# Transformer block: gated linear attention, sparse softmax attention and expert routing

A Trainium2 kernel in Tile, and a series of changes to it. Each change is traced through the code, then its result is given.

The kernel divides a 92 KB per-partition SBUF tile `G` and a 64 KB tile `Q1` into views `V(kb, n)` and `Q(kb, n)`, and PSUM into tags `A`, `B` and `C` with two, three and one slots. Each tile of 128 rows of `x` is normalised, transposed on TensorE and kept as a high and a low part in `hnh` and `hnl`, so that `mm3` forms each product from three matmuls. A chunked linear attention then carries its state through small slots of `G`, softmax attention over selected keys walks the pairs `(i, hp)`, and `Moe` gathers, computes and scatters routed rows. Views of one tile that share bytes are ordered in the order of the code: a read waits for the earlier write, and a write waits for earlier reads and writes. A PSUM slot passes to the next tile of its tag once the last reader of the present one is done.

## The inputs

The reference program's inputs, by name, type and shape:

~~~text
x: float32 [1, 1024, 1024]
g_mix: float32 [1, 1024]
w_in: float32 [1, 1024, 5432]
w_alpha2: float32 [1, 16, 256]
b_alpha: float32 [1, 256]
g_gla: float32 [1, 128]
w_br_gla: float32 [1, 512, 1024]
g_q: float32 [1, 64]
g_k: float32 [1, 64]
rel_bias: float32 [32, 8]
w_br_att: float32 [1, 512, 1024]
w_out: float32 [1, 1024, 1024]
g_ffn: float32 [1, 1024]
w_rg: float32 [1, 1024, 4]
b_rg: float32 [1, 4]
w_re: float32 [1, 1024, 32]
b_re: float32 [1, 32]
w_gate: float32 [1, 32, 1024, 128]
w_up: float32 [1, 32, 1024, 128]
w_down: float32 [1, 32, 128, 1024]
~~~

## The kernel

This version passes the check below. Parts that the changes do not touch are left out, as marked.

~~~python
import math
from contextlib import ExitStack
import numpy as np
import concourse.bass as bass
import concourse.tile as tile
from concourse import mybir
from concourse.bass import ds
from concourse._compat import with_exitstack
F32 = mybir.dt.float32
F32R = mybir.dt.float32r
BF16 = mybir.dt.bfloat16
I32 = mybir.dt.int32
AF = mybir.ActivationFunctionType
ALU = mybir.AluOpType
AX = mybir.AxisListType
PSUM = bass.MemoryType.PSUM
DRAM = bass.MemoryType.DRAM
SCHED = mybir.DependencyInfo(mybir.DependencyClass.NoSync, mybir.DependencyReason.SCHED_ONLY)
SYNC = mybir.DependencyInfo(mybir.DependencyClass.Sync, mybir.DependencyReason.SCHED_ONLY)
P = 128
G_KB, Q1_KB, TOP_KB = 92, 64, 51.5
T = 1024
D = 1024
NT = T // P
KT = D // P
H = 8
EPS = 1e-6
NEG = -1e30
SENT = -3.0e38
R = 96
OOB = 1 << 20
NE = 32
NB = 10
SLOTS = (NB + 1) * R
C_QA, C_KA, C_VA, C_RA, C_ALR = 0, 256, 512, 1024, 1536
C_QB, C_KB, C_VB, C_QI, C_GA, C_GB = 1552, 2064, 2576, 3088, 3384, 4408
def _bucket(rel):
    n = np.abs(rel)
    nf = np.maximum(n, 1).astype(np.float32)
    large = 8 + (np.log(nf / np.float32(8)) / np.float32(math.log(16.0)) * np.float32(8)).astype(np.int32)
    large = np.minimum(large, 15)
    return np.where(rel > 0, 16, 0) + np.where(n < 8, n, large)
_COLS = [("ident", P), ("suf", P), ("lt", P), ("ones", P), ("cmask", P), ("ind2", 2), ("iota_e", NE),
         ("tok", NT), ("tie8", 8), ("tie4", 4), ("thr", NB), ("pid", 1)]
_OFF = {}
# ... lines 46 to 49 left out
C_W = _o
def _constants():
    c = np.zeros((P, C_W), np.float32)
    p = np.arange(P)
    def put(name, v):
        o, w = _OFF[name]
        c[:, o:o + w] = v
# ... lines 57 to 72 left out
    oh[:, 512 + NE * NB:] = np.tile(np.arange(NB) + 1, NE)[None, :]
# ... lines 74 to 79 left out
def block_kernel(ctx, tc, x, g_mix, w_in, w_alpha2, b_alpha, g_gla, w_br_gla, g_q, g_k, rel_bias, w_br_att,
# ... lines 81 to 86 left out
    sb = ctx.enter_context(tc.tile_pool(name="sb", bufs=1))
    psA = ctx.enter_context(tc.tile_pool(name="psA", bufs=2, space=PSUM))
    psB = ctx.enter_context(tc.tile_pool(name="psB", bufs=3, space=PSUM))
    psC = ctx.enter_context(tc.tile_pool(name="psC", bufs=1, space=PSUM))
    drp = ctx.enter_context(tc.tile_pool(name="drp", bufs=1, space=DRAM))
    G = sb.tile([P, G_KB * 256], F32, name="G")
    q1s = ctx.enter_context(ExitStack())
    Q1 = q1s.enter_context(tc.tile_pool(name="q1", bufs=1, reuse_waits="tile")).tile([P, Q1_KB * 256], F32R, name="Q1")
    def V(kb, n, dt=F32):
        o = int(kb * 256)
        assert o + n <= G_KB * 256
        a = G[:, o:o + n]
        return a if dt is F32 else a.bitcast(dt)
    def Q(kb, n):
        return Q1[:, int(kb * 256):int(kb * 256) + n]
    phase = ctx.enter_context(ExitStack())
    def new_phase(name):
        phase.close()
        return phase.enter_context(tc.tile_pool(name=name, bufs=1, reuse_waits="tile"))
    def dump(name, ap):
        if name in dbg:
            nc.sync.dma_start(dbg[name], ap)
    def bankA(name):
        return psA.tile([P, 2, 512], F32, tag="A", name=name)
    def bankB(name):
        return psB.tile([P, 512], F32, tag="B", name=name)
    def bankC(name):
        return psC.tile([P, 512], F32, tag="C", name=name)
    def f(ap):
        return ap.bitcast(F32)
    cc = V(0, C_W)
    gmix = V(81, 1024)
    xts = [V(o, 1024) for o in (39, 43, 12, 16, 20, 24)]
    def load_x(i, eng):
        eng.dma_start(xts[i % 6], x[i * P:(i + 1) * P, :])
    load_x(0, nc.sync)
    nc.sync.dma_start(gmix, g_mix.to_broadcast([P, D]))
    nc.sync.dma_start(cc, cst)
    def C(name):
        o, w = _OFF[name]
        return cc[:, o:o + w]
    ident = C("ident")
    co = [C_W]
    def small(n, dt=F32):
        o = co[0]
        co[0] += n
        assert co[0] <= 12 * 256, co[0]
        a = G[:, o:o + n]
        return a if dt is F32 else a.bitcast(dt)
    sm_i = {}
    def ring(name, n, bufs):
        if name not in sm_i:
            sm_i[name] = [[small(n) for _ in range(bufs)], 0]
        r = sm_i[name]
        r[1] += 1
        return r[0][(r[1] - 1) % bufs]
# ... lines 143 to 146 left out
    MAGIC = 0x5F3759DF
    def rsqrt(dst, ss, n, w):
        v, t, r = (ring(f"{k}_{w}", w, 2) for k in ("nv", "nt", "nr"))
        nc.vector.tensor_scalar(v, ss, 1.0 / n, EPS, op0=ALU.mult, op1=ALU.add)
        nc.vector.tensor_scalar(r.bitcast(I32), v.bitcast(I32), 1, None, op0=ALU.logical_shift_right)
        nc.vector.tensor_scalar(r.bitcast(I32), r.bitcast(I32), -1.0, float(MAGIC), op0=ALU.mult, op1=ALU.add)
        for k in range(3):
            nc.vector.tensor_mul(t, r, r)
            nc.vector.scalar_tensor_tensor(t, t, -0.5, v, op0=ALU.mult, op1=ALU.mult)
            nc.vector.scalar_tensor_tensor(dst if k == 2 else r, t, 1.5, r, op0=ALU.add, op1=ALU.mult)
    nc.scalar.preload_act_table_set("natural_log_exp_and_others")
    def rstd_of(dst, ss, n):
        nc.scalar.activation(dst, ss, AF.Ln, scale=1.0 / n, bias=epsc)
        nc.scalar.activation(dst, dst, AF.Exp, scale=-0.5)
    Q2t = new_phase("top1").tile([P, 32 * 256], F32R, name="Q2")
    side = ctx.enter_context(ExitStack())
    def new_side(name):
        side.close()
        return side.enter_context(tc.tile_pool(name=name, bufs=1, side="right", reuse_waits="tile"))
    def Q2(kb, n):
        return Q2t[:, int(kb * 256):int(kb * 256) + n]
    hnh = Q(0, 8192).rearrange("p (k t) -> p k t", k=KT)
    hnl = Q(32, 8192).rearrange("p (k t) -> p k t", k=KT)
    def wchunk(raw, hi, lo, kt, n, parts, eng=None):
        r3, hi, lo = (t.rearrange("p (k c) -> p k c", k=kt) for t in (raw, hi, lo))
        c0 = 0
        for src, w in parts:
            nc.sync.dma_start(r3[:, :, c0:c0 + w], src.rearrange("(k p) c -> p k c", p=P))
            c0 += w
        nc.scalar.activation(hi, r3, AF.Copy)
        (eng or nc.vector).tensor_sub(lo, r3, f(hi))
        return hi, lo
    def mm3(o, kt, lh, ll, rh, rl):
        seq = []
        for k in range(kt):
            seq += [(lh(k), rh(k)), (lh(k), rl(k)), (ll(k), rh(k))]
        for i, (a, b) in enumerate(seq):
            nc.tensor.matmul(o, a, b, start=(i == 0), stop=(i == len(seq) - 1))
    def tcproj(o, i, wh, wl, c0, n):
        s = slice(i * P, (i + 1) * P)
        mm3(o, KT, lambda k: hnh[:, k, s], lambda k: hnl[:, k, s],
            lambda k: wh[:, k, c0:c0 + n], lambda k: wl[:, k, c0:c0 + n])
    wslot = [0]
    def next_w(kt, n, parts):
        b = 16 * (wslot[0] % 2)
        wslot[0] += 1
        eng = nc.gpsimd if wslot[0] > 8 else None
        return wchunk(V(29, kt * n), Q2(b, kt * n), Q2(b + 8, kt * n), kt, n, parts, eng)
    IW = 312
    s1 = new_side("side1")
    KL = 5
    rawi, wih = (t.rearrange("p (k c) -> p k c", k=KT) for t in (V(29, KT * IW), Q2(0, KT * IW)))
    wils = [t.rearrange("p (k c) -> p k c", c=IW) for t in (Q2(9.75, KL * IW), s1.tile([P, (KT - KL) * IW], F32R, name="wil")[:, :])]
    for k0 in (0, 4):
        ks = slice(k0, k0 + 4)
        for c0, w, o in ((C_QI, 296, 0), (C_ALR, 16, 296)):
            nc.sync.dma_start(rawi[:, ks, o:o + w], w_in[:, c0:c0 + w].rearrange("(k p) c -> p k c", p=P)[:, ks])
        if k0 == 0:
            load_x(1, nc.sync)
    for i in range(2, 6):
        load_x(i, nc.sync)
    def split_wi(k0, k1):
        nc.scalar.activation(wih[:, k0:k1], rawi[:, k0:k1], AF.Copy)
        for m, (b0, b1) in enumerate(((k0, min(k1, KL)), (max(k0, KL), k1))):
            if b0 < b1:
                nc.vector.tensor_sub(wils[m][:, b0 - KL * m:b1 - KL * m], rawi[:, b0:b1], f(wih[:, b0:b1]))
    wslot[0] = 1
    wa = small(256)
    nc.sync.dma_start(wa[:16], w_alpha2[0])
    nc.sync.dma_start(wa[16:17], b_alpha)
    gq8, gk8, ggl = small(1), small(1), small(1)
    for hh in range(2):
        nc.sync.dma_start(gq8[64 * hh:64 * hh + 64], g_q.rearrange("a d -> d a"))
        nc.sync.dma_start(gk8[64 * hh:64 * hh + 64], g_k.rearrange("a d -> d a"))
    nc.sync.dma_start(ggl, g_gla.rearrange("a d -> d a"))
    nc.vector.tensor_scalar(gq8, gq8, 0.125, None, op0=ALU.mult)
    nc.vector.tensor_scalar(ggl, ggl, 0.5, None, op0=ALU.mult)
    wisc = small(NT * 8).rearrange("p (i h) -> p i h", i=NT)
    qir = V(59, 1536).rearrange("p (i c) -> p i c", i=NT - 2)
    kist = s1.tile([P, 1024], F32R, name="kist")[:, :]
    qst = [s1.tile([P, 1024], F32R, name=f"qs{j}") for j in range(2)]
    alrT = V(55, 1024)
    Et = V(65, 2048).rearrange("p (i c) -> p i c", i=NT)
    qT = V(73, 2048).rearrange("p (a t) -> p a t", a=2)
    dec = small(32).rearrange("p (a c) -> p a c", a=2)
    def norm_x(i):
        ts_ = slice(i * P, (i + 1) * P)
        xt = xts[i % 6]
        xs = V(47 + 4 * (i % 2), 1024)
        ss = ring("ss", 1, 2)
        nc.scalar.activation(xs, xt, AF.Square, accum_out=ss)
        rs = ring("rs", 1, 2)
        rstd_of(rs, ss, D)
        nc.vector.scalar_tensor_tensor(xs, xt, rs, gmix, op0=ALU.mult, op1=ALU.mult)
        if i < 2:
            load_x(i + 6, nc.gpsimd)
        pt = bankA(f"xT{i}")
        ptf = pt.rearrange("p a (b t) -> p (a b) t", b=4)
        for k in range(KT):
            nc.tensor.transpose(ptf[:, k, :], xs[:, k * P:(k + 1) * P], ident)
        if i == 0:
            split_wi(0, 4)
        nc.scalar.activation(hnh[:, :, ts_], ptf, AF.Copy)
        nc.vector.tensor_sub(hnl[:, :, ts_], ptf, f(hnh[:, :, ts_]))
    norm_x(0)
    split_wi(4, 8)
    norm_x(1)
    for i in range(NT):
        ts_ = slice(i * P, (i + 1) * P)
        if i + 2 < NT:
            norm_x(i + 2)
        pp = bankB(f"pidx{i}")
        mm3(pp[:, :IW], KT, lambda k: hnh[:, k, ts_], lambda k: hnl[:, k, ts_],
            lambda k: wih[:, k, :], lambda k: wils[k // KL][:, k % KL, :])
        if i >= 2:
            nc.scalar.activation(qir[:, i - 2, :], pp[:, :256], AF.Copy)
            nc.vector.tensor_scalar(wisc[:, i, :], pp[:, 288:296], 8 ** -0.5 * 32 ** -0.5, None, op0=ALU.mult)
        ka = ring("ka", 145, 2)
        nc.vector.tensor_copy(ka[:, 0:P].rearrange("p (j d) -> p j d", j=4),
                              pp[:, 256:288][:, None, :].to_broadcast([P, 4, 32]))
        nc.vector.tensor_copy(ka[:, P:P + 16], pp[:, 296:312])
        nc.gpsimd.memset(ka[:, P + 16:P + 17], 1.0)
        p2 = bankC(f"pka{i}")
        nc.tensor.transpose(p2[:, 0:P], ka[:, 0:P], ident)
        nc.tensor.transpose(p2[0:17, P:2 * P], ka[:, P:P + 17], ident)
        nc.vector.tensor_copy(kist[:, ts_], p2[:, 0:P])
        for j in (1, 3):
            q = slice(32 * j, 32 * j + 32)
            nc.vector.tensor_sub(kist[q, ts_], p2[q, 0:P], f(kist[q, ts_]))
        nc.vector.tensor_copy(alrT[:17, ts_], p2[0:17, P:2 * P])
# ... lines 277 to 297 left out
    for i in range(2, NT):
        W = (i + 1) * P
# ... lines 300 to 311 left out
        for h in range(H):
# ... lines 313 to 320 left out
            else:
                nc.vector.scalar_tensor_tensor(scv, rl, wisc[:, i, h:h + 1], scv, op0=ALU.mult, op1=ALU.add)
        nc.gpsimd.memset(sc[i][:64, W - 64:], NEG)
        dump(f"sc{i}", sc[i])
    if stop == "idx":
        return
    wh, wl = next_w(KT, 256, [(w_in[:, C_KA:C_KA + 256], 256)])
    for i in range(NT):
        pp = bankB(f"pk{i}")
        tcproj(pp[:, :256], i, wh, wl, 0, 256)
        nc.vector.tensor_mul(Et[:, i, :], pp[:, :256], Et[:, i, :])
    wh, wl = next_w(KT, 256, [(w_in[:, C_QA:C_QA + 256], 256)])
    for a in range(2):
        for th in range(2):
            pp = bankB(f"pqa{a}{th}")
            cs, t2 = slice(a * P, (a + 1) * P), slice(th * 512, th * 512 + 512)
            mm3(pp, KT, lambda k: wh[:, k, cs], lambda k: wl[:, k, cs], lambda k: hnh[:, k, t2], lambda k: hnl[:, k, t2])
            nc.scalar.activation(qT[:, a, t2], pp, AF.Copy, scale=0.125)
    vo = V(39, 4096).rearrange("p (i c) -> p i c", i=NT)
    sns = [V(55 + j, 256) for j in range(4)]
    nc.gpsimd.memset(sns[3], 0.0)
    us, osss = {}, {}
    def keys_values(i):
        pu = bankA(f"pu{i}")[:, :, :256].rearrange("p s (a d) -> p s a d", a=2)
        for s in range(2):
            r64 = slice(64 * s, 64 * s + 64)
            for h in range(4):
                a, hh = divmod(h, 2)
                nc.tensor.matmul(pu[64 * hh:64 * hh + 64, s, a, :], Et[r64, i, h * 64:(h + 1) * 64],
                                 vo[r64, i, h * P:(h + 1) * P], start=True, stop=True)
        us[i] = V((63, 90)[i % 2], 512).rearrange("p (s a d) -> p s a d", s=2, a=2)
        nc.scalar.activation(us[i], pu, AF.Copy)
        for s in range(2):
            c = 2 * i + s
            for a in range(2):
                da = slice(a * P, (a + 1) * P)
                nc.vector.scalar_tensor_tensor(sns[c % 4][:, da], sns[(c + 3) % 4][:, da], dec[:, a, c:c + 1], us[i][:, s, a, :],
                                               op0=ALU.mult, op1=ALU.add)
    def queries(i):
        po = bankA(f"po{i}")
        pov = po[:, :, :256].rearrange("p b (a d) -> p a b d", a=2)
        for s in range(2):
            c = 2 * i + s
            for h in range(4):
                a, hh = divmod(h, 2)
                d64 = slice(64 * hh, 64 * hh + 64)
                nc.tensor.matmul(po[64 * s:64 * s + 64, hh, a * P:(a + 1) * P], qT[d64, a, c * 64:(c + 1) * 64],
                                 sns[c % 4][d64, a * P:(a + 1) * P], start=True, stop=True)
        if i % 4 == 0:
            osss[0] = ring("oss", 16, 2).rearrange("p (i h) -> p i h", i=4)
        oss = osss[0]
        for h in range(4):
            a, hh = divmod(h, 2)
            jk = V(81 + 0.5 * (4 * (i % 2) + h), P)
            nc.scalar.activation(jk, po[:, hh, a * P:(a + 1) * P], AF.Square, accum_out=oss[:, i % 4, h:h + 1])
        nc.scalar.activation(vo[:, i, :].rearrange("p (a b d) -> p a b d", a=2, b=2), pov, AF.Copy)
        if i % 4 == 3:
            rs = ring("rs16", 16, 2)
            rsqrt(rs, oss.rearrange("p i h -> p (i h)"), 128, 16)
            for j in range(4):
                v4 = vo[:, i - 3 + j, :].rearrange("p (h d) -> p h d", h=4)
                nc.vector.tensor_mul(v4, v4, rs[:, 4 * j:4 * j + 4, None].to_broadcast([P, 4, P]))
    for a in range(2):
        wh, wl = next_w(KT, 256, [(w_in[:, C_VA + 256 * a:C_VA + 256 * a + 256], 256)])
        for i in range(NT):
            pp = bankB(f"pv{a}{i}")
            tcproj(pp[:, :256], i, wh, wl, 0, 256)
            nc.scalar.activation(vo[:, i, a * 256:(a + 1) * 256], pp[:, :256], AF.Copy)
            if a == 1:
                if i >= 1 + 1:
                    queries(i - 1 - 1)
                if i >= 1:
                    keys_values(i - 1)
    for i in range(NT, NT + 1 + 1):
        if i == NT:
            keys_values(i - 1)
        queries(i - 1 - 1)
    oTd = drp.tile([512, T], F32, name="oTd")
    def to_T(i):
        pt = bankC(f"poT{i}").rearrange("p (h t) -> p h t", h=4)
        for h in range(4):
            nc.tensor.transpose(pt[:, h, :], vo[:, i, h * P:(h + 1) * P], ident)
        ot = V(59 + 2 * (i % 2), 512).rearrange("p (h t) -> p h t", h=4)
        nc.scalar.activation(ot, pt, AF.Copy, scale=ggl)
        nc.sync.dma_start(oTd.rearrange("(h d) t -> d h t", h=4)[:, :, i * P:(i + 1) * P], ot)
    nr = 0
    for a in range(2):
        wh, wl = next_w(KT, 256, [(w_in[:, C_RA + 256 * a:C_RA + 256 * a + 256], 256)])
        for i in range(NT):
            pp = bankB(f"pra{a}{i}")
            tcproj(pp[:, :256], i, wh, wl, 0, 256)
            th = V(85 + nr % 2, 256)
            t2 = V(87 + nr % 2, 256)
            nr += 1
            nc.scalar.activation(th, pp[:, :256], AF.Tanh, scale=0.5)
            nc.scalar.activation(t2, pp[:, :256], AF.Copy)
            nc.vector.scalar_tensor_tensor(t2, th, 1.0, t2, op0=ALU.add, op1=ALU.mult)
            vv = vo[:, i, a * 256:(a + 1) * 256]
            nc.gpsimd.tensor_mul(vv, vv, t2)
            if a == 1 and i >= 2:
                to_T(i - 2)
    for i in range(NT - 2, NT):
        to_T(i)
    dump("oT", oTd.rearrange("(h d) t -> d h t", h=4))
    if stop == "gla":
        return
# ... lines 427 to 429 left out
    nc.sync.dma_start(ohs[:32], onehot[:32, :384])
    pl = bankC("plut")
    nc.tensor.matmul(pl[:8, :384], rb[:32, :8], ohs[:32, :384], start=True, stop=True)
    lut = V(90.5, 384)
    nc.vector.tensor_copy(lut[:8], pl[:8, :384])
    lutd = drp.tile([8, 384], F32, name="lutd")
    nc.sync.dma_start(lutd, lut[:8])
    s2 = new_side("side2")
    Tb = s2.tile([P, 2048], F32, name="Tb").rearrange("p (h s) -> p h s", h=H)
    rb2 = s2.tile([P, 1024], F32, name="rbc")[:, :]
    rbct = [rb2[:, :512], rb2[:, 512:]]
    sm7 = s2.tile([P, 7 * 256], F32, name="sm7")[:, :]
    sm0 = bands = [sm7[:, 256 * j:256 * j + 256] for j in range(7)]
    gd = [drp.tile([D, T], F32, name=f"gd{g}") for g in range(2)]
    ng = 0
    for g, c0 in ((0, C_GA), (1, C_GB)):
        for c4 in range(4):
# ... lines 447 to 461 left out
            for a in range(2):
                pg = bankA(f"pg{g}{c4}{a}")
                cs = slice(a * P, (a + 1) * P)
                for th in range(2):
                    t2 = slice(th * 512, th * 512 + 512)
                    mm3(pg[:, th, :], KT, lambda k: wh[:, k, cs], lambda k: wl[:, k, cs],
                        lambda k: hnh[:, k, t2], lambda k: hnl[:, k, t2])
                tg = V((81, 85, 59)[ng % 3], 1024)
                ng += 1
                nc.scalar.activation(tg, pg.rearrange("p a b -> p (a b)"), AF.Tanh, scale=0.5)
                nc.sync.dma_start(gd[g][(2 * c4 + a) * P:(2 * c4 + a + 1) * P, :], tg)
    kf = V(55, 4096).rearrange("p (i c) -> p i c", i=NT)
    qf = V(71, 4096).rearrange("p (i c) -> p i c", i=NT)
    vf = V(39, 4096).rearrange("p (i c) -> p i c", i=NT)
    kst = Q(0, 8192).rearrange("p (h t) -> p h t", h=H)
    qhh, qlo = ([hnl[:, :, (2 * j + m) * P:(2 * j + m + 1) * P] for j in range(2)] * 4 for m in range(2))
    PTt = [V(29, 1024), V(33, 1024), V(87, 512), V(89, 512)]
    atf = kf.rearrange("p i (a t) -> p i a t", a=4)
    lohi = (slice(0, 64), slice(64, P))
    def prep(i):
        ts_ = slice(i * P, (i + 1) * P)
        for src, g8, isk in ((kf, gk8, True), (qf, gq8, False)):
            pk = bankB(f"p{'k' if isk else 'q'}T{i}").rearrange("p (a t) -> p a t", a=4)
            for a in range(4):
                nc.tensor.transpose(pk[:, a, :], src[:, i, a * P:(a + 1) * P], ident)
            for j, r in enumerate(lohi):
                if isk:
                    hi, hi2, lo = kst[:64, j::2, ts_], None, kst[64:, j::2, ts_]
                else:
                    hi, hi2, lo = qhh[i][:64, j::2, :], qhh[i][64:, j::2, :], qlo[i][:64, j::2, :]
                nc.scalar.activation(hi, pk[r], AF.Copy, scale=g8[r])
                if hi2 is not None:
                    nc.scalar.activation(hi2, pk[r], AF.Copy, scale=g8[r])
                nc.vector.scalar_tensor_tensor(lo, pk[r], g8[:64], f(hi), op0=ALU.mult, op1=ALU.subtract)
    cnt = {"sm": 0, "sm0": 0, "band": 2, "pt": 0}
    def nxt(name, tiles):
        cnt[name] += 1
        return tiles[(cnt[name] - 1) % len(tiles)]
    rs8s, sms, pavs, pLs = {}, {}, {}, {}
    def logits(i, h):
        W = (i + 1) * P
        nb = min(W, 256)
        n1 = W - nb
        pieces = {640: [(0, 0, 384), (1, 384, 256)]}.get(W, [(0, 0, min(W, 512))] + ([(1, 512, W - 512)] if W > 512 else []))
        band = Tb[:, h, 256 - nb:]
        if i >= 2:
            band = nxt("band", bands)
            nc.gpsimd.tensor_tensor(band, Tb[:, h, :], sc[i][:, n1:], op=ALU.add)
        if W > 512:
            pS = bankA(f"pL{i}_{h}")
        else:
            if h % 2 == 0:
                pLs[i] = bankA(f"pL{i}_{h}")
            pS = pLs[i][:, h % 2:, :]
        for (b, n0, n) in pieces:
            nc.tensor.matmul(pS[:, b, :n], qhh[i][:, h, :], kst[:, h, n0:n0 + n], start=True, stop=False)
            nc.tensor.matmul(pS[:, b, :n], qlo[i][:64, h, :], kst[:64, h, n0:n0 + n], start=False, stop=True)
        sf = pS.rearrange("p a b -> p (a b)")
        sm = nxt("sm", smt) if i > 1 else nxt("sm0", sm0)
        sms[i, h] = sm
        nm = ring("nm", 2, 4)
        b0 = 512 if W == 640 else n1
        if n1:
            nc.vector.tensor_tensor_reduce(out=sm[:, :n1], in0=sf[:, :n1], in1=sc[i][:, :n1], scale=-1.0, scalar=bigc,
                                           op0=ALU.add, op1=ALU.min, accum_out=nm[:, 0:1])
        nc.vector.tensor_tensor_reduce(out=sm[:, n1:W], in0=sf[:, b0:b0 + nb], in1=band, scale=-1.0,
                                       scalar=nm[:, 0:1] if n1 else bigc, op0=ALU.add, op1=ALU.min,
                                       accum_out=nm[:, 1:2])
        if i not in rs8s:
            rs8s[i] = ring("rs8", 8, 2)
        nc.scalar.activation(sm[:, :W], sm[:, :W], AF.Exp, scale=-1.0, bias=nm[:, 1:2], accum_out=rs8s[i][:, h:h + 1])
    def ptrans(i, h):
        PT = nxt("pt", PTt).rearrange("p (b t) -> p b t", t=P)
        sm = sms.pop((i, h))
        for b0 in range(0, i + 1, 4):
            n = min(4, i + 1 - b0)
            pt = bankB(f"pPT{i}_{h}_{b0}").rearrange("p (b t) -> p b t", b=4)
            for b in range(n):
                nc.tensor.transpose(pt[:, b, :], sm[:, (b0 + b) * P:(b0 + b + 1) * P], ident)
            if (b0 // 4 + h) % 2:
                nc.scalar.activation(PT[:, b0:b0 + n, :], pt[:, :n, :], AF.Copy)
            else:
                nc.vector.tensor_copy(PT[:, b0:b0 + n, :], pt[:, :n, :])
        return PT
    def values(i, hp, PTs):
        if hp == 0:
            pavs[i] = bankC(f"pav{i}").rearrange("p (a t) -> p a t", a=4)
        for b in range(i + 1):
            for hh in range(2):
                h = 2 * hp + hh
                nc.tensor.matmul(pavs[i][64 * hh:64 * hh + 64, hp, :], vf[:, b, h * 64:(h + 1) * 64], PTs[hh][:, b, :],
                                 start=(b == 0), stop=(b == i))
        if hp < 3:
            return
        at = atf[:, i]
        nc.scalar.activation(at, pavs[i], AF.Copy)
        rec = ring("rec8", 8, 2)
        nc.vector.reciprocal(rec, rs8s[i])
        rbc = rbct[i % 2]
        nc.vector.tensor_copy(rbc.rearrange("p (h d) -> p h d", h=H), rec[:, :, None].to_broadcast([P, H, 64]))
        prb = bankB(f"prb{i}").rearrange("p (a t) -> p a t", a=4)
        for a in range(4):
            nc.tensor.transpose(prb[:, a, :], rbc[:, a * P:(a + 1) * P], ident)
        nc.vector.tensor_mul(at, at, prb)
    pairs = [(i, hp) for i in range(NT) for hp in range(4)]
    steps, late = 0, []
    def step():
        nonlocal steps
        i, hp = pairs[steps]
        steps += 1
        PTs = []
        for hh in range(2):
            if steps < len(pairs):
                i2, hp2 = pairs[steps]
                logits(i2, 2 * hp2 + hh)
            PTs.append(ptrans(i, 2 * hp + hh))
        if late:
            values(*late.pop())
        late.append((i, hp, PTs))
        if hp == 1 and 1 <= i < NT - 1:
            prep(i + 1)
    nj = 0
    for dst, c0 in ((kf, C_KB), (qf, C_QB)):
        for a in range(2):
            wh, wl = next_w(KT, 256, [(w_in[:, c0 + 256 * a:c0 + 256 * a + 256], 256)])
            for i in range(NT):
                pp = bankB(f"pqkv{c0}_{a}_{i}")
                tcproj(pp[:, :256], i, wh, wl, 0, 256)
                dd = dst[:, i, a * 256:(a + 1) * 256]
                if i == 0:
                    qss = ring("qss", 32, 2).rearrange("p (i h) -> p i h", i=NT)
                nc.scalar.activation(dd, pp[:, :256], AF.Copy)
                for h in range(4):
                    jk = V(87 + nj % 4, 64)
                    nj += 1
                    nc.scalar.activation(jk, dd[:, 64 * h:64 * h + 64], AF.Square, accum_out=qss[:, i, h:h + 1])
            rs = ring("rs32", 32, 2)
            rsqrt(rs, qss.rearrange("p i h -> p (i h)"), 64, 32)
            d4 = dst[:, :, a * 256:(a + 1) * 256].rearrange("p i (h d) -> p i h d", h=4)
            nc.vector.tensor_mul(d4, d4, rs.rearrange("p (i h) -> p i h", i=NT)[:, :, :, None].to_broadcast([P, NT, 4, 64]))
    wv = [next_w(KT, 256, [(w_in[:, C_VB + 256 * a:C_VB + 256 * a + 256], 256)]) for a in range(2)]
    for m, (a, i) in enumerate((a, i) for g in ((0, 1, 2), (3, 4), (5, 6), (7,)) for a in range(2) for i in g):
        pp = bankB(f"pv{i}_{a}")
        tcproj(pp[:, :256], i, *wv[a], 0, 256)
        nc.scalar.activation(vf[:, i, a * 256:(a + 1) * 256], pp[:, :256], AF.Copy)
        if m == 7:
            prep(0)
        if m == 8:
            prep(1)
            logits(0, 0)
            logits(0, 1)
        if 9 <= m:
# ... lines 614 to 617 left out
    for i in range(2, NT):
        for r in range(32):
            m8 = ring("m8", 8, 2)
            nc.vector.max(out=m8, in_=sc[i])
            nc.vector.match_replace(out=sc[i], in_to_replace=m8, in_values=sc[i], imm_value=SENT)
        nc.vector.tensor_scalar(sc[i], sc[i], SENT, NEG, op0=ALU.not_equal, op1=ALU.mult)
        dump(f"mk{i}", sc[i])
    if stop == "sel":
        return
    p3 = new_phase("top2")
    smt = [p3.tile([P, 1024], F32, name=f"sm{j}")[:, :] for j in range(6)]
    cnt["pt"] = 2
    PTt[2:] = [V(87, 1024)] + [p3.tile([P, 1024], F32, name=f"PT{j}")[:, :] for j in range(2)]
    while steps < len(pairs):
        step()
    values(*late.pop())
    for i in range(NT):
        dump(f"at{i}", atf[:, i])
    if stop == "att":
# ... lines 637 to 639 left out
    wbt = [p4.tile([P, 2048], F32R, name=f"wb{j}") for j in range(2)]
    atht = p4.tile([P, 4096], F32R, name="ath")
    atlt = p4.tile([P, 4096], F32R, name="atl")
    oTh = hnl[:, :, 512:].rearrange("p (h a) t -> p h a t", a=2)
    oTl, ath, atl = (t.rearrange("p (h a t) -> p h a t", h=4, a=2) for t in (Q(0, 4096), atht, atlt))
    for h in range(4):
        o4 = V(71 + 4 * h, 1024).rearrange("p (a t) -> p a t", a=2)
        nc.sync.dma_start(o4, oTd[h * P:(h + 1) * P, :].rearrange("d (a t) -> d a t", a=2))
        nc.scalar.activation(oTh[:, h], o4, AF.Copy)
        nc.vector.tensor_sub(oTl[:, h], o4, f(oTh[:, h]))
    woh, wol = ([Q(o, 4096).rearrange("p (k c) -> p k c", k=KT) for o in oo] for oo in ((16, 0), (32, 48)))
# ... lines 651 to 691 left out
    xp = ctx.enter_context(tc.tile_pool(name="xp", bufs=1, side="right", reuse_waits="tile"))
    raws = [(t[:, :2048], t[:, 2048:]) for t in [xp.tile([P, 3072], F32, name="rawx")]]
    p5s = ctx.enter_context(ExitStack())
    p5 = p5s.enter_context(tc.tile_pool(name="top4", bufs=1, side="right", reuse_waits="tile"))
    mh, ml = ([p5.tile([P, 1024], F32R, name=f"{n}{j}").rearrange("p (k t) -> p k t", k=KT) for j in range(2)] for n in ("mh", "ml"))
    x1t = [p5.tile([P, 1024], F32, name=f"x1{j}")[:, :] for j in range(3)]
    h2t = [V(53, 1024), p5.tile([P, 1024], F32, name="h2b")[:, :]]
    hTt = p5.tile([P, 1024], F32, name="hT")
    tab = drp.tile([SLOTS * NE, 2], I32, name="tab")
# ... lines 701 to 717 left out
    h2d = drp.tile([T, D], F32, name="h2d")
    moe = Moe(nc, tc, V, C, bankA, bankB, bankC, drp, h2d, out, lg, tab, onehot, w_gate, w_up, w_down, ident, raws)
    def split_mix(i):
        nc.scalar.activation(mh[i % 2], mxt[i], AF.Copy)
        nc.vector.tensor_sub(ml[i % 2], mxt[i], f(mh[i % 2]))
        nc.sync.dma_start(x1t[i % 3], x[i * P:(i + 1) * P, :])
    pws = {}
    def project(i, hf):
        if hf == 0:
            pws[i] = bankA(f"pw{i}")
        mm3(pws[i][:, hf, :], KT, lambda k: mh[i % 2][:, k, :], lambda k: ml[i % 2][:, k, :],
            lambda k: woh[hf][:, k, :], lambda k: wol[hf][:, k, :])
    def norm_route(i):
# ... lines 731 to 753 left out
        nc.vector.scalar_tensor_tensor(lg[:, i, :], plg[:, :36], rs, br, op0=ALU.mult, op1=ALU.add)
        def rows(late=None):
            q = nc.vector.scalar_tensor_tensor(h2, x1, rs, gffn, op0=ALU.mult, op1=ALU.mult)
            if late:
                after(q, late)
            nc.gpsimd.dma_start(h2d[ts_, :], h2)
        return rows
    def after(late, early):
        tc.add_manual_dep(late.ins, early.ins.name, SCHED, reason="order of issue")
# ... lines 763 to 779 left out
    vp = phase.enter_context(tc.tile_pool(name="vp", bufs=1, reuse_waits="tile"))
# ... lines 781 to 788 left out
    vp2 = p5s.enter_context(tc.tile_pool(name="vp2", bufs=1, side="right", reuse_waits="tile"))
# ... lines 790 to 793 left out
class Moe:
    def __init__(self, nc, tc, V, C, bankA, bankB, bankC, drp, h2d, out, lg, tab, onehot, w_gate, w_up, w_down, ident, raws):
        for k, v in list(locals().items()):
            if k != "self":
# ... lines 798 to 810 left out
    def keep(self, m):
        a = self.V(self.ko / 256, m)
        self.ko += m
        assert self.ko <= 20.75 * 256
        return a
    def load(self, j, wg=None, wu=None, wd=None, late=None):
# ... lines 817 to 823 left out
        if late:
            self.tc.add_manual_dep(q.ins, late.ins.name, SYNC, reason="the tokens' rows come first")
# ... lines 826 to 828 left out
    def route(self, i0, i1, early=None):
# ... lines 830 to 834 left out
        def big(*shape):
            m = int(np.prod(shape))
            a = V(bo[0] / 256, m)
            bo[0] += m
            assert bo[0] <= end
            if len(shape) == 1:
                return a
            names = "abcd"[:len(shape)]
            return a.rearrange(f"p ({' '.join(names)}) -> p {' '.join(names)}",
                               **{names[j]: shape[j] for j in range(len(shape))})
        def bc(ap, shape):
            return ap.to_broadcast(shape)
# ... lines 847 to 849 left out
        def first_max(dst, src, tie, w, m):
            nc.vector.tensor_reduce(m, src, axis=AX.X, op=ALU.max)
            nc.vector.tensor_tensor(dst, src, bc(m[:, :, None], [P, n, w]), op=ALU.is_equal)
            nc.vector.tensor_mul(dst, dst, bc(tie[:, None, :], [P, n, w]))
            nc.vector.tensor_reduce(tt, dst, axis=AX.X, op=ALU.max)
            nc.vector.tensor_tensor(dst, dst, bc(tt[:, :, None], [P, n, w]), op=ALU.is_equal)
# ... lines 856 to 873 left out
        for i in range(n):
            s = slice(i * NE, (i + 1) * NE)
            q = nc.tensor.matmul(pp[:, s], C("lt"), cnf[:, i, :], start=True, stop=False)
            if early:
                self.tc.add_manual_dep(q.ins, early.ins.name, SCHED, reason="order of issue")
# ... lines 879 to 910 left out
    def finish_routing(self, dump):
# ... lines 912 to 917 left out
        def big(m):
            o[0] += m
            assert o[0] <= 18.5 * 256
            return V(o[0] / 256 - m / 256, m)
# ... lines 922 to 939 left out
        lstd = self.drp.tile([P, 4], I32, name="lstd")
# ... lines 941 to 944 left out
    def begin(self, vp):
        n0 = len(self.raws)
        self.raws += [(t[:, :2048], t[:, 2048:]) for t in [vp.tile([P, 3072], F32, name=f"raw{j}") for j in range(3)]]
        for j in range(n0, len(self.raws)):
            self.load(j)
        self.XG = [vp.tile([P, 1024], F32, name=f"xg{j}")[:, :] for j in range(4)]
        for t in self.XG:
            self.nc.gpsimd.memset(t, 0.0)
    def run(self, vp, stop):
        nc, tc, V, ident = self.nc, self.tc, self.V, self.ident
        NR, XG = len(self.raws), self.XG
        AC = [V(o, 1024) for o in (68, 72, 53, 12)][:4]
        HD = [V(57 + 1.5 * j, 384) for j in range(2)]
        WG, XT = ([[vp.tile([P, m], F32R, name=f"{nm}{j}{q}")[:, :] for q in "hl"] for j in range(2)]
                  for nm, m in (("wg", 2048), ("xt", KT * R)))
        def split(j, raw, late=False):
            hi, lo = WG[j % 2]
            for n in range(2):
                s = slice(1024 * n, 1024 * n + 1024)
                nc.scalar.activation(hi[:, s], raw[0][:, s], AF.Copy)
                q = nc.vector.tensor_sub(lo[:, s], raw[0][:, s], hi[:, s].bitcast(F32))
                if late:
                    tc.add_manual_dep(q.ins, self.routed.ins.name, SCHED, reason="routing first")
        def mm3(o, pairs):
            seq = [q for (lh, ll), (rh, rl) in pairs for q in ((lh, rh), (lh, rl), (ll, rh))]
            for i, (a, b) in enumerate(seq):
                nc.tensor.matmul(o, a, b, start=(i == 0), stop=(i == len(seq) - 1))
        done = {}
        def gather_x(j, idx):
            return nc.gpsimd.indirect_dma_start(out=XG[j % 4][:R], out_offset=None, in_=self.h2d,
                                         in_offset=bass.IndirectOffsetOnAxis(ap=idx, axis=0),
                                         bounds_check=T - 1, oob_is_err=False)
        def xpose(j):
            pt = self.bankA(f"pxg{j}").rearrange("p a (b t) -> p (a b) t", b=4)
            xg = XG[j % 4]
            for k in range(KT):
                nc.tensor.transpose(pt[:, k, :R], xg[:R, k * P:(k + 1) * P], ident[:R, :R])
            xh, xl = (t.rearrange("p (k t) -> p k t", k=KT) for t in XT[j % 2])
            nc.scalar.activation(xh, pt[:, :, :R], AF.Copy)
            nc.vector.tensor_sub(xl, pt[:, :, :R], xh.bitcast(F32))
        def gate_up(j):
            w = [t.rearrange("p (k c) -> p k c", k=KT) for t in WG[j % 2]]
            x = [t.rearrange("p (k t) -> p k t", k=KT) for t in XT[j % 2]]
            pg = self.bankB(f"pgu{j}")
            mm3(pg[:R, :256], [([t[:, k, :] for t in x], [t[:, k, :] for t in w]) for k in range(KT)])
            th, hd = HD[j % 2][:, 0:P], HD[j % 2][:, P:2 * P]
            nc.scalar.activation(th[:R], pg[:R, :P], AF.Tanh, scale=0.5)
            nc.vector.scalar_tensor_tensor(hd[:R], th[:R], 1.0, pg[:R, :P], op0=ALU.add, op1=ALU.mult)
            nc.vector.tensor_mul(hd[:R], hd[:R], pg[:R, P:256])
        def hid_T(j):
            hd, hT = HD[j % 2][:, P:2 * P], HD[j % 2][:, 2 * P:3 * P]
            ph = self.bankC(f"phd{j}")
            nc.tensor.transpose(ph[:, :R], hd[:R], ident[:R, :R])
            nc.scalar.activation(hT[:, :R], ph[:, :R], AF.Copy)
        def down(j, raw, wgt):
            hT = HD[j % 2][:, 2 * P:3 * P]
            for half in range(2):
                py = self.bankB(f"py{j}{half}")
                s = slice(512 * half, 512 * half + 512)
                nc.tensor.matmul(py[:R], hT[:, :R], raw[1][:, s], start=True, stop=True)
                av = AC[j % 4][:R, s]
                if half:
                    nc.scalar.activation(av, py[:R], AF.Copy, scale=wgt)
                else:
                    nc.vector.tensor_scalar(av, py[:R], wgt, None, op0=ALU.mult)
        def scatter(j, idx):
            return nc.gpsimd.indirect_dma_start(out=self.out, out_offset=bass.IndirectOffsetOnAxis(ap=idx, axis=0),
                                                in_=AC[j % 4][:R], in_offset=None, bounds_check=T - 1, oob_is_err=False,
                                                compute_op=ALU.add)
        def apart(a, g):
            for q in range(4):
                if q != g:
                    for b in done.get(q, []):
                        tc.declare_no_dep(a.ins, b.ins, reason="tokens of another group")
            done.setdefault(g, []).append(a)
# ... lines 1020 to 1063 left out
_INS = ['x', 'g_mix', 'w_in', 'w_alpha2', 'b_alpha', 'g_gla', 'w_br_gla', 'g_q', 'g_k', 'rel_bias', 'w_br_att', 'w_out',
        'g_ffn', 'w_rg', 'b_rg', 'w_re', 'b_re', 'w_gate', 'w_up', 'w_down']
_OUTS = [((1, 1024, 1024), 'float32')]
def kernel(**inputs):
# ... lines 1068 to 1075 left out
    for name, a in feeds:
        arrays[f"in_{name}_dram"] = a
        args.append(nc.dram_tensor(f"in_{name}_dram", a.shape, _mybir.dt.from_np(a.dtype), kind="ExternalInput").ap())
    for i, (shape, dtype) in enumerate(_OUTS):
        dt = _mybir.dt.from_np(np.dtype(dtype))
        args.append(nc.dram_tensor(f"out_{i}_dram", shape, dt, kind="ExternalOutput").ap())
# ... lines 1082 to 1087 left out
~~~

## The check

Each version is built for the chip and then run in the instruction-level simulator with its race detector on. The run must end, and the outputs must be finite and agree with the reference within bounds. A version can fail by a data race (a PSUM bank conflict among them), a semaphore race, a deadlock, NaN or inf, wrong values, a read of memory that it has not written, or a refusal by the build. The simulator fills memory that was never written with NaN and refuses most reads of bytes that still belong to an earlier tile. Tile gives a tile its slot at its first write; tiles of one tag take their slots in the order in which the code first writes them, while other ready work may be reordered; a deadlock over slots is found when the kernel is built.

## Change 1, to the kernel above

~~~diff
--- before.py
+++ after.py
@@ -352,10 +352,9 @@
         nc.scalar.activation(us[i], pu, AF.Copy)
         for s in range(2):
             c = 2 * i + s
-            for a in range(2):
-                da = slice(a * P, (a + 1) * P)
-                nc.vector.scalar_tensor_tensor(sns[c % 4][:, da], sns[(c + 3) % 4][:, da], dec[:, a, c:c + 1], us[i][:, s, a, :],
-                                               op0=ALU.mult, op1=ALU.add)
+            new, old = (sns[m % 4].rearrange("p (a d) -> p a d", a=2) for m in (c, c + 3))
+            nc.gpsimd.tensor_mul(new, old, dec[:, :, c:c + 1].to_broadcast([P, 2, P]))
+            nc.gpsimd.tensor_add(new, new, us[i][:, s])
     def queries(i):
         po = bankA(f"po{i}")
         pov = po[:, :, :256].rearrange("p b (a d) -> p a b d", a=2)
@@ -413,14 +412,16 @@
             t2 = V(87 + nr % 2, 256)
             nr += 1
             nc.scalar.activation(th, pp[:, :256], AF.Tanh, scale=0.5)
-            nc.scalar.activation(t2, pp[:, :256], AF.Copy)
-            nc.vector.scalar_tensor_tensor(t2, th, 1.0, t2, op0=ALU.add, op1=ALU.mult)
+            nc.vector.scalar_tensor_tensor(t2, th, 1.0, pp[:, :256], op0=ALU.add, op1=ALU.mult)
             vv = vo[:, i, a * 256:(a + 1) * 256]
-            nc.gpsimd.tensor_mul(vv, vv, t2)
-            if a == 1 and i >= 2:
-                to_T(i - 2)
-    for i in range(NT - 2, NT):
-        to_T(i)
+            nc.vector.tensor_mul(vv, vv, t2)
+            if a == 1:
+                pt = bankC(f"poT{i}").rearrange("p (h t) -> p h t", h=4)
+                for h in range(4):
+                    nc.tensor.transpose(pt[:, h, :], vo[:, i, h * P:(h + 1) * P], ident)
+                ot = V(59 + 2 * (i % 2), 512).rearrange("p (h t) -> p h t", h=4)
+                nc.scalar.activation(ot, pt, AF.Copy, scale=ggl)
+                nc.sync.dma_start(oTd.rearrange("(h d) t -> d h t", h=4)[:, :, i * P:(i + 1) * P], ot)
     dump("oT", oTd.rearrange("(h d) t -> d h t", h=4))
     if stop == "gla":
         return
~~~

The change moves the state update in `keys_values` to two `nc.gpsimd` instructions, lets the gating read `pp` directly and multiply on `nc.vector`, and transposes each `vo` tile without delay. Two things are to be checked: whether `sns[c % 4]` holds the same state as before when `queries` reads it, and whether every transpose into `poT` reads `vo[:, i]` after its gating in both halves.

For chunk `c`, `tensor_mul` writes `old` times `dec[:, :, c:c + 1]` into both 128-column halves of `new`, and `tensor_add` adds `us[i][:, s]`: the same recurrence. Chunk 0 takes `old` from the zeroed `sns[3]`. All operands lie in SBUF, which matters because the Trainium skill's page "PSUM — Partial Sum Buffer" bars GpSimd from PSUM. In trip `i`, `queries(i - 1 - 1)` reads chunks 2i-4 and 2i-3, the newest two; `keys_values(i)` overwrites their slots one trip later and waits for the matmuls. In the tail, `keys_values(7)` fills slots 2 and 3, `queries(6)` reads 0 and 1, `queries(7)` reads 2 and 3.

The pass `a == 0` gates columns 0 to 255 of all eight tiles. The pass `a == 1` gates columns 256 to 511 of tile `i` directly before its four transposes, which read those bytes and wait. `t2` has `pp` as its only PSUM input. The single `C` slot frees after the copy into `ot`, which needs nothing later, and `ot` alternates between KB 59 and 61.

Verdict: it passes the check.

Result: the version passed the check.

## Change 2, to the kernel above

~~~diff
--- before.py
+++ after.py
@@ -387,14 +387,14 @@
             tcproj(pp[:, :256], i, wh, wl, 0, 256)
             nc.scalar.activation(vo[:, i, a * 256:(a + 1) * 256], pp[:, :256], AF.Copy)
             if a == 1:
-                if i >= 1 + 1:
-                    queries(i - 1 - 1)
+                if i >= 2 + 1:
+                    queries(i - 2 - 1)
                 if i >= 1:
                     keys_values(i - 1)
-    for i in range(NT, NT + 1 + 1):
+    for i in range(NT, NT + 2 + 1):
         if i == NT:
             keys_values(i - 1)
-        queries(i - 1 - 1)
+        queries(i - 2 - 1)
     oTd = drp.tile([512, T], F32, name="oTd")
     def to_T(i):
         pt = bankC(f"poT{i}").rearrange("p (h t) -> p h t", h=4)
~~~

The change makes `queries` run one tile further behind `keys_values`, in the loop over `vo` and in the tail after it. Two things are to be checked: whether the two `bankA` slots are still released in time for each `pu` and `po`, and whether `sns[c % 4]` still holds the state of chunk `c` at every `queries` call, tail included.

`pu` and `po` share the two slots of tag `A`. Each `pu` is read by one ScalarE copy into `us[i]`, each `po` by four `AF.Square` activations and one copy into `vo`. None of these reads needs a later tile of the tag, so every slot comes free and no circle arises.

Chunk `c` lives in `sns[c % 4]` until chunk `c + 4` overwrites it. In the loop, `queries(i - 2 - 1)` reads chunks 2i-6 and 2i-5. `keys_values(i - 1)`, which writes chunks 2i-2 and 2i-1 into the same two slots, stands after it, so tiles 0 to 4 get their own states.

The tail has the opposite order. At `i == NT`, with `NT` equal to 8, `keys_values(7)` comes first and writes chunks 14 and 15 into `sns[2]` and `sns[3]`. `queries(5)` follows and needs chunks 10 and 11, whose slots are also 2 and 3. Its matmuls wait for the new writes and multiply `qT` by states four chunks too late. The accesses are ordered, so there is no race, but rows 640 to 767 are wrong.

Verdict: it gives wrong values.

Result: the version gave wrong values.

~~~text
output 0 (1, 1024, 1024): relative error 3.154e-01 (under 2e-2 is asked for); farthest at (0, 695, 158): -4.041234970092773 for 2.4507641792297363
~~~

## Change 3, on top of change 1

~~~diff
--- before.py
+++ after.py
@@ -115,12 +115,6 @@
     def f(ap):
         return ap.bitcast(F32)
     cc = V(0, C_W)
-    gmix = V(81, 1024)
-    xts = [V(o, 1024) for o in (39, 43, 12, 16, 20, 24)]
-    def load_x(i, eng):
-        eng.dma_start(xts[i % 6], x[i * P:(i + 1) * P, :])
-    load_x(0, nc.sync)
-    nc.sync.dma_start(gmix, g_mix.to_broadcast([P, D]))
     nc.sync.dma_start(cc, cst)
     def C(name):
         o, w = _OFF[name]
@@ -167,6 +161,8 @@
         return Q2t[:, int(kb * 256):int(kb * 256) + n]
     hnh = Q(0, 8192).rearrange("p (k t) -> p k t", k=KT)
     hnl = Q(32, 8192).rearrange("p (k t) -> p k t", k=KT)
+    gmix = V(81, 1024)
+    nc.sync.dma_start(gmix, g_mix.to_broadcast([P, D]))
     def wchunk(raw, hi, lo, kt, n, parts, eng=None):
         r3, hi, lo = (t.rearrange("p (k c) -> p k c", k=kt) for t in (raw, hi, lo))
         c0 = 0
@@ -197,19 +193,11 @@
     KL = 5
     rawi, wih = (t.rearrange("p (k c) -> p k c", k=KT) for t in (V(29, KT * IW), Q2(0, KT * IW)))
     wils = [t.rearrange("p (k c) -> p k c", c=IW) for t in (Q2(9.75, KL * IW), s1.tile([P, (KT - KL) * IW], F32R, name="wil")[:, :])]
-    for k0 in (0, 4):
-        ks = slice(k0, k0 + 4)
-        for c0, w, o in ((C_QI, 296, 0), (C_ALR, 16, 296)):
-            nc.sync.dma_start(rawi[:, ks, o:o + w], w_in[:, c0:c0 + w].rearrange("(k p) c -> p k c", p=P)[:, ks])
-        if k0 == 0:
-            load_x(1, nc.sync)
-    for i in range(2, 6):
-        load_x(i, nc.sync)
-    def split_wi(k0, k1):
-        nc.scalar.activation(wih[:, k0:k1], rawi[:, k0:k1], AF.Copy)
-        for m, (b0, b1) in enumerate(((k0, min(k1, KL)), (max(k0, KL), k1))):
-            if b0 < b1:
-                nc.vector.tensor_sub(wils[m][:, b0 - KL * m:b1 - KL * m], rawi[:, b0:b1], f(wih[:, b0:b1]))
+    nc.sync.dma_start(rawi[:, :, 0:296], w_in[:, C_QI:C_QI + 296].rearrange("(k p) c -> p k c", p=P))
+    nc.sync.dma_start(rawi[:, :, 296:], w_in[:, C_ALR:C_ALR + 16].rearrange("(k p) c -> p k c", p=P))
+    nc.scalar.activation(wih, rawi, AF.Copy)
+    nc.vector.tensor_sub(wils[0], rawi[:, :KL], f(wih[:, :KL]))
+    nc.vector.tensor_sub(wils[1], rawi[:, KL:], f(wih[:, KL:]))
     wslot[0] = 1
     wa = small(256)
     nc.sync.dma_start(wa[:16], w_alpha2[0])
@@ -229,32 +217,22 @@
     Et = V(65, 2048).rearrange("p (i c) -> p i c", i=NT)
     qT = V(73, 2048).rearrange("p (a t) -> p a t", a=2)
     dec = small(32).rearrange("p (a c) -> p a c", a=2)
-    def norm_x(i):
+    for i in range(NT):
         ts_ = slice(i * P, (i + 1) * P)
-        xt = xts[i % 6]
+        xt = V(39 + 4 * (i % 2), 1024)
         xs = V(47 + 4 * (i % 2), 1024)
+        nc.sync.dma_start(xt, x[ts_, :])
         ss = ring("ss", 1, 2)
         nc.scalar.activation(xs, xt, AF.Square, accum_out=ss)
         rs = ring("rs", 1, 2)
         rstd_of(rs, ss, D)
         nc.vector.scalar_tensor_tensor(xs, xt, rs, gmix, op0=ALU.mult, op1=ALU.mult)
-        if i < 2:
-            load_x(i + 6, nc.gpsimd)
         pt = bankA(f"xT{i}")
         ptf = pt.rearrange("p a (b t) -> p (a b) t", b=4)
         for k in range(KT):
             nc.tensor.transpose(ptf[:, k, :], xs[:, k * P:(k + 1) * P], ident)
-        if i == 0:
-            split_wi(0, 4)
         nc.scalar.activation(hnh[:, :, ts_], ptf, AF.Copy)
         nc.vector.tensor_sub(hnl[:, :, ts_], ptf, f(hnh[:, :, ts_]))
-    norm_x(0)
-    split_wi(4, 8)
-    norm_x(1)
-    for i in range(NT):
-        ts_ = slice(i * P, (i + 1) * P)
-        if i + 2 < NT:
-            norm_x(i + 2)
         pp = bankB(f"pidx{i}")
         mm3(pp[:, :IW], KT, lambda k: hnh[:, k, ts_], lambda k: hnl[:, k, ts_],
             lambda k: wih[:, k, :], lambda k: wils[k // KL][:, k % KL, :])
@@ -385,23 +363,41 @@
             pp = bankB(f"pv{a}{i}")
             tcproj(pp[:, :256], i, wh, wl, 0, 256)
             nc.scalar.activation(vo[:, i, a * 256:(a + 1) * 256], pp[:, :256], AF.Copy)
-            if a == 1:
-                if i >= 1 + 1:
-                    queries(i - 1 - 1)
-                if i >= 1:
-                    keys_values(i - 1)
-    for i in range(NT, NT + 1 + 1):
-        if i == NT:
-            keys_values(i - 1)
-        queries(i - 1 - 1)
+    sprev = V(55, 256)
+    nc.gpsimd.memset(sprev, 0.0)
+    for i in range(NT):
+        if i % 4 == 0:
+            oss = ring("oss", 16, 2).rearrange("p (i h) -> p i h", i=4)
+        po = bankA(f"po{i}")
+        pov = po[:, :, :256].rearrange("p b (a d) -> p a b d", a=2)
+        for s in range(2):
+            c = 2 * i + s
+            r64 = slice(64 * s, 64 * s + 64)
+            pu = bankC(f"pu{c}")
+            for h in range(4):
+                a, hh = divmod(h, 2)
+                nc.tensor.matmul(pu[64 * hh:64 * hh + 64, a * P:(a + 1) * P], Et[r64, i, h * 64:(h + 1) * 64],
+                                 vo[r64, i, h * P:(h + 1) * P], start=True, stop=True)
+            sn = V(55 + 1 + (c % 3), 256)
+            for a in range(2):
+                nc.vector.scalar_tensor_tensor(sn[:, a * P:(a + 1) * P], sprev[:, a * P:(a + 1) * P],
+                                               dec[:, a, c:c + 1], pu[:, a * P:(a + 1) * P], op0=ALU.mult, op1=ALU.add)
+            sprev = sn
+            for h in range(4):
+                a, hh = divmod(h, 2)
+                d64 = slice(64 * hh, 64 * hh + 64)
+                nc.tensor.matmul(po[r64, hh, a * P:(a + 1) * P], qT[d64, a, c * 64:(c + 1) * 64],
+                                 sn[d64, a * P:(a + 1) * P], start=True, stop=True)
+        jk = V(81 + 2 * (i % 2), 512)
+        nc.scalar.activation(jk.rearrange("p (a b d) -> p a b d", a=2, b=2), pov, AF.Square)
+        nc.scalar.activation(vo[:, i, :].rearrange("p (a b d) -> p a b d", a=2, b=2), pov, AF.Copy)
+        nc.vector.tensor_reduce(oss[:, i % 4, :], jk.rearrange("p (h d) -> p h d", h=4), axis=AX.X, op=ALU.add)
+        if i % 4 == 3:
+            rs = ring("rs16", 16, 2)
+            rsqrt(rs, oss.rearrange("p i h -> p (i h)"), 128, 16)
+            v4 = vo[:, i - 3:i + 1, :].rearrange("p i (h d) -> p (i h) d", h=4)
+            nc.vector.tensor_mul(v4, v4, rs[:, :, None].to_broadcast([P, 16, P]))
     oTd = drp.tile([512, T], F32, name="oTd")
-    def to_T(i):
-        pt = bankC(f"poT{i}").rearrange("p (h t) -> p h t", h=4)
-        for h in range(4):
-            nc.tensor.transpose(pt[:, h, :], vo[:, i, h * P:(h + 1) * P], ident)
-        ot = V(59 + 2 * (i % 2), 512).rearrange("p (h t) -> p h t", h=4)
-        nc.scalar.activation(ot, pt, AF.Copy, scale=ggl)
-        nc.sync.dma_start(oTd.rearrange("(h d) t -> d h t", h=4)[:, :, i * P:(i + 1) * P], ot)
     nr = 0
     for a in range(2):
         wh, wl = next_w(KT, 256, [(w_in[:, C_RA + 256 * a:C_RA + 256 * a + 256], 256)])
~~~

The change replaces the prefetched `x` loads by loads inside the tile loop, the split `wih` preparation by an unsplit one before that loop, and the `keys_values`/`queries` calls by one loop over chunks. Two things are to be checked: whether each `sn` slot keeps its chunk's state until the `po` matmuls and the next update have read it, and whether each `xt` holds tile `i` for both its readers.

`sn` is 1 KB at KB 56, 57 or 58 by `c % 3`, and the zeroed first `sprev` is KB 55. Chunk `c` writes both 128-column halves of its slot from `sprev` and `pu`. Its `po` matmuls then read the slot, and chunk `c + 1` reads it as `sprev` while writing the next one. Chunk `c + 3` writes the slot again, stands after both readers and waits for them. In the single `C` slot, `pu` of chunk `c + 1` waits for the two VectorE reads of the previous `pu`, which need nothing later. The copy into `vo[:, i, :]` stands after the `pu` matmuls of both chunks that read it.

`xt` is KB 39 to 43 for even `i` and 43 to 47 for odd, clear of `rawi` at 29 to 38.75 and `xs` at 47 to 55. `AF.Square` and the product with `gmix` both wait for the transfer of `x[ts_, :]`. The transfer for tile `i + 2` stands after both reads and waits for them, so each reader finds tile `i`.

Verdict: it passes the check.

Result: the version passed the check.

## Change 4, on top of change 3

~~~diff
--- before.py
+++ after.py
@@ -315,48 +315,6 @@
             mm3(pp, KT, lambda k: wh[:, k, cs], lambda k: wl[:, k, cs], lambda k: hnh[:, k, t2], lambda k: hnl[:, k, t2])
             nc.scalar.activation(qT[:, a, t2], pp, AF.Copy, scale=0.125)
     vo = V(39, 4096).rearrange("p (i c) -> p i c", i=NT)
-    sns = [V(55 + j, 256) for j in range(4)]
-    nc.gpsimd.memset(sns[3], 0.0)
-    us, osss = {}, {}
-    def keys_values(i):
-        pu = bankA(f"pu{i}")[:, :, :256].rearrange("p s (a d) -> p s a d", a=2)
-        for s in range(2):
-            r64 = slice(64 * s, 64 * s + 64)
-            for h in range(4):
-                a, hh = divmod(h, 2)
-                nc.tensor.matmul(pu[64 * hh:64 * hh + 64, s, a, :], Et[r64, i, h * 64:(h + 1) * 64],
-                                 vo[r64, i, h * P:(h + 1) * P], start=True, stop=True)
-        us[i] = V((63, 90)[i % 2], 512).rearrange("p (s a d) -> p s a d", s=2, a=2)
-        nc.scalar.activation(us[i], pu, AF.Copy)
-        for s in range(2):
-            c = 2 * i + s
-            new, old = (sns[m % 4].rearrange("p (a d) -> p a d", a=2) for m in (c, c + 3))
-            nc.gpsimd.tensor_mul(new, old, dec[:, :, c:c + 1].to_broadcast([P, 2, P]))
-            nc.gpsimd.tensor_add(new, new, us[i][:, s])
-    def queries(i):
-        po = bankA(f"po{i}")
-        pov = po[:, :, :256].rearrange("p b (a d) -> p a b d", a=2)
-        for s in range(2):
-            c = 2 * i + s
-            for h in range(4):
-                a, hh = divmod(h, 2)
-                d64 = slice(64 * hh, 64 * hh + 64)
-                nc.tensor.matmul(po[64 * s:64 * s + 64, hh, a * P:(a + 1) * P], qT[d64, a, c * 64:(c + 1) * 64],
-                                 sns[c % 4][d64, a * P:(a + 1) * P], start=True, stop=True)
-        if i % 4 == 0:
-            osss[0] = ring("oss", 16, 2).rearrange("p (i h) -> p i h", i=4)
-        oss = osss[0]
-        for h in range(4):
-            a, hh = divmod(h, 2)
-            jk = V(81 + 0.5 * (4 * (i % 2) + h), P)
-            nc.scalar.activation(jk, po[:, hh, a * P:(a + 1) * P], AF.Square, accum_out=oss[:, i % 4, h:h + 1])
-        nc.scalar.activation(vo[:, i, :].rearrange("p (a b d) -> p a b d", a=2, b=2), pov, AF.Copy)
-        if i % 4 == 3:
-            rs = ring("rs16", 16, 2)
-            rsqrt(rs, oss.rearrange("p i h -> p (i h)"), 128, 16)
-            for j in range(4):
-                v4 = vo[:, i - 3 + j, :].rearrange("p (h d) -> p h d", h=4)
-                nc.vector.tensor_mul(v4, v4, rs[:, 4 * j:4 * j + 4, None].to_broadcast([P, 4, P]))
     for a in range(2):
         wh, wl = next_w(KT, 256, [(w_in[:, C_VA + 256 * a:C_VA + 256 * a + 256], 256)])
         for i in range(NT):
@@ -472,7 +430,7 @@
     vf = V(39, 4096).rearrange("p (i c) -> p i c", i=NT)
     kst = Q(0, 8192).rearrange("p (h t) -> p h t", h=H)
     qhh, qlo = ([hnl[:, :, (2 * j + m) * P:(2 * j + m + 1) * P] for j in range(2)] * 4 for m in range(2))
-    PTt = [V(29, 1024), V(33, 1024), V(87, 512), V(89, 512)]
+    PTt = [V(29, 1024), V(33, 1024), V(87, 1024)]
     atf = kf.rearrange("p i (a t) -> p i a t", a=4)
     lohi = (slice(0, 64), slice(64, P))
     def prep(i):
@@ -490,11 +448,11 @@
                 if hi2 is not None:
                     nc.scalar.activation(hi2, pk[r], AF.Copy, scale=g8[r])
                 nc.vector.scalar_tensor_tensor(lo, pk[r], g8[:64], f(hi), op0=ALU.mult, op1=ALU.subtract)
-    cnt = {"sm": 0, "sm0": 0, "band": 2, "pt": 0}
+    cnt = {"sm": 0, "sm0": 0, "band": 0, "pt": 0}
     def nxt(name, tiles):
         cnt[name] += 1
         return tiles[(cnt[name] - 1) % len(tiles)]
-    rs8s, sms, pavs, pLs = {}, {}, {}, {}
+    rs8s, sms, pavs = {}, {}, {}
     def logits(i, h):
         W = (i + 1) * P
         nb = min(W, 256)
@@ -504,12 +462,7 @@
         if i >= 2:
             band = nxt("band", bands)
             nc.gpsimd.tensor_tensor(band, Tb[:, h, :], sc[i][:, n1:], op=ALU.add)
-        if W > 512:
-            pS = bankA(f"pL{i}_{h}")
-        else:
-            if h % 2 == 0:
-                pLs[i] = bankA(f"pL{i}_{h}")
-            pS = pLs[i][:, h % 2:, :]
+        pS = bankA(f"pL{i}_{h}")
         for (b, n0, n) in pieces:
             nc.tensor.matmul(pS[:, b, :n], qhh[i][:, h, :], kst[:, h, n0:n0 + n], start=True, stop=False)
             nc.tensor.matmul(pS[:, b, :n], qlo[i][:64, h, :], kst[:64, h, n0:n0 + n], start=False, stop=True)
@@ -528,7 +481,7 @@
             rs8s[i] = ring("rs8", 8, 2)
         nc.scalar.activation(sm[:, :W], sm[:, :W], AF.Exp, scale=-1.0, bias=nm[:, 1:2], accum_out=rs8s[i][:, h:h + 1])
     def ptrans(i, h):
-        PT = nxt("pt", PTt).rearrange("p (b t) -> p b t", t=P)
+        PT = nxt("pt", PTt).rearrange("p (b t) -> p b t", b=8)
         sm = sms.pop((i, h))
         for b0 in range(0, i + 1, 4):
             n = min(4, i + 1 - b0)
@@ -561,7 +514,7 @@
             nc.tensor.transpose(prb[:, a, :], rbc[:, a * P:(a + 1) * P], ident)
         nc.vector.tensor_mul(at, at, prb)
     pairs = [(i, hp) for i in range(NT) for hp in range(4)]
-    steps, late = 0, []
+    steps = 0
     def step():
         nonlocal steps
         i, hp = pairs[steps]
@@ -572,9 +525,7 @@
                 i2, hp2 = pairs[steps]
                 logits(i2, 2 * hp2 + hh)
             PTs.append(ptrans(i, 2 * hp + hh))
-        if late:
-            values(*late.pop())
-        late.append((i, hp, PTs))
+        values(i, hp, PTs)
         if hp == 1 and 1 <= i < NT - 1:
             prep(i + 1)
     nj = 0
@@ -597,14 +548,13 @@
             d4 = dst[:, :, a * 256:(a + 1) * 256].rearrange("p i (h d) -> p i h d", h=4)
             nc.vector.tensor_mul(d4, d4, rs.rearrange("p (i h) -> p i h", i=NT)[:, :, :, None].to_broadcast([P, NT, 4, 64]))
     wv = [next_w(KT, 256, [(w_in[:, C_VB + 256 * a:C_VB + 256 * a + 256], 256)]) for a in range(2)]
-    for m, (a, i) in enumerate((a, i) for g in ((0, 1, 2), (3, 4), (5, 6), (7,)) for a in range(2) for i in g):
+    for m, (a, i) in enumerate((a, 2 * g + j) for g in range(4) for a in range(2) for j in range(2)):
         pp = bankB(f"pv{i}_{a}")
         tcproj(pp[:, :256], i, *wv[a], 0, 256)
         nc.scalar.activation(vf[:, i, a * 256:(a + 1) * 256], pp[:, :256], AF.Copy)
+        if m in (4, 7):
+            prep(m // 5)
         if m == 7:
-            prep(0)
-        if m == 8:
-            prep(1)
             logits(0, 0)
             logits(0, 1)
         if 9 <= m:
@@ -623,11 +573,9 @@
         return
     p3 = new_phase("top2")
     smt = [p3.tile([P, 1024], F32, name=f"sm{j}")[:, :] for j in range(6)]
-    cnt["pt"] = 2
-    PTt[2:] = [V(87, 1024)] + [p3.tile([P, 1024], F32, name=f"PT{j}")[:, :] for j in range(2)]
+    PTt += [p3.tile([P, 1024], F32, name=f"PT{j}")[:, :] for j in range(2)]
     while steps < len(pairs):
         step()
-    values(*late.pop())
     for i in range(NT):
         dump(f"at{i}", atf[:, i])
     if stop == "att":
~~~

The change deletes the unused state functions, uses three full `PTt` tiles, starts the `band` count at 0, gives each head its own `pL`, calls `values` undelayed, and reorders the `pv` projections. Two things are to be checked: whether `prep` overwrites `hnh` and `hnl` columns only after their last `tcproj`, and whether each `bands` write finds the `sm0` tile in those bytes already transposed.

`prep(i)` writes `kst` over the `hnh` columns of tile `i`, and `qhh[i]`, `qlo[i]` over `hnl` columns: tiles 0 and 1 for `prep(0)`, tiles 2 and 3 for `prep(1)`. Tiles 0 and 1 are projected at `m` 0 to 3, tiles 2 and 3 at 4 to 7. `prep(0)` comes at 4 and `prep(1)` at 7, below that trip's `tcproj`, so this holds.

`bands` and `sm0` are the same seven slices of `sm7`. Head `h` of tile `i` takes `sm0` number 8i + h, so heads 6 and 7 of tile 1, numbers 14 and 15, sit in slices 0 and 1. In the step for pair (1, 3), `logits(2, 0)` precedes `ptrans(1, 6)`, and a count of 0 gives it slice 0; `logits(2, 1)` takes slice 1 before `ptrans(1, 7)`.

The transposes therefore read `Tb` plus `sc[2]`, with `NEG` of -1e30 at unselected keys, instead of probabilities. `values` multiplies that by `vf`. Through lines that are left out, tile 1 carries this magnitude on to `x1t[1]`, the buffer that `split_mix(1)` fills, and the squares that its norm needs exceed fp32's range and become infinite.

Verdict: it produces NaN or inf.

Result: the version produced NaN or inf.

~~~text
NonfiniteError: dt.float32@x11_7183_set:[[1024, 128], [1, 512]]_acted has 65536 nonfinite elements, 100%
~~~

## Change 5, to the kernel above

~~~diff
--- before.py
+++ after.py
@@ -238,8 +238,6 @@
         rs = ring("rs", 1, 2)
         rstd_of(rs, ss, D)
         nc.vector.scalar_tensor_tensor(xs, xt, rs, gmix, op0=ALU.mult, op1=ALU.mult)
-        if i < 2:
-            load_x(i + 6, nc.gpsimd)
         pt = bankA(f"xT{i}")
         ptf = pt.rearrange("p a (b t) -> p (a b) t", b=4)
         for k in range(KT):
@@ -352,10 +350,9 @@
         nc.scalar.activation(us[i], pu, AF.Copy)
         for s in range(2):
             c = 2 * i + s
-            for a in range(2):
-                da = slice(a * P, (a + 1) * P)
-                nc.vector.scalar_tensor_tensor(sns[c % 4][:, da], sns[(c + 3) % 4][:, da], dec[:, a, c:c + 1], us[i][:, s, a, :],
-                                               op0=ALU.mult, op1=ALU.add)
+            new, old = (sns[m % 4].rearrange("p (a d) -> p a d", a=2) for m in (c, c + 3))
+            nc.gpsimd.tensor_mul(new, old, dec[:, :, c:c + 1].to_broadcast([P, 2, P]))
+            nc.gpsimd.tensor_add(new, new, us[i][:, s])
     def queries(i):
         po = bankA(f"po{i}")
         pov = po[:, :, :256].rearrange("p b (a d) -> p a b d", a=2)
@@ -417,9 +414,9 @@
             nc.vector.scalar_tensor_tensor(t2, th, 1.0, t2, op0=ALU.add, op1=ALU.mult)
             vv = vo[:, i, a * 256:(a + 1) * 256]
             nc.gpsimd.tensor_mul(vv, vv, t2)
-            if a == 1 and i >= 2:
-                to_T(i - 2)
-    for i in range(NT - 2, NT):
+            if a == 1 and i >= 3:
+                to_T(i - 3)
+    for i in range(NT - 3, NT):
         to_T(i)
     dump("oT", oTd.rearrange("(h d) t -> d h t", h=4))
     if stop == "gla":
~~~

The change removes the `load_x(i + 6, nc.gpsimd)` call from `norm_x`, moves the state update in `keys_values` to `nc.gpsimd`, and delays `to_T` by one more tile. Two things are to be checked: whether `sns[c % 4]` holds chunk `c`'s state whenever `queries` reads it, and whether `xts[i % 6]` holds tile `i` of `x` at every `norm_x(i)`.

For chunk `c`, `tensor_mul` writes `old` times `dec` into both halves of `sns[c % 4]` and `tensor_add` adds `us[i][:, s]`, all in SBUF. In trip `i`, `queries(i - 1 - 1)` reads chunks 2i-4 and 2i-3, and `keys_values(i)` reuses their slots only in the next trip. In the tail, `keys_values(7)` fills slots 2 and 3 while `queries(6)` reads slots 0 and 1. The states are right. `to_T` also reaches all eight tiles: 0 to 4 in the loop, 5 to 7 after it.

`xts` has six views. `load_x(0, nc.sync)`, `load_x(1, nc.sync)` and the loop over `range(2, 6)` fill them with tiles 0 to 5. The deleted call, made in `norm_x(0)` and `norm_x(1)`, loaded tiles 6 and 7 into `xts[0]` and `xts[1]`. Now `norm_x(6)` reads `xts[0]`, which holds tile 0, and `norm_x(7)` reads `xts[1]`, which holds tile 1. Those bytes are written and finite, and no access races. Columns 768 to 1023 of `hnh` and `hnl` thus repeat rows 0 to 255, and every projection of the last 256 rows is wrong.

Verdict: it gives wrong values.

Result: the version gave wrong values.

~~~text
output 0 (1, 1024, 1024): relative error 5.207e-01 (under 2e-2 is asked for); farthest at (0, 928, 384): 3.84145188331604 for -4.293665409088135
~~~
